# A change to a kernel

A Trainium2 kernel in Tile. Each change is traced through the code before it is run; then its result is given, and at the end why.

## The inputs

From the reference program:

~~~python
D_MODEL = 1024
BATCH = 1
SEQ = 512
DEPTH = 2
FOX_HEADS = 8
FOX_HEAD_DIM = 64
DIFF_HEADS = 4
DIFF_HEAD_DIM = 64
DIFF_V_DIM = 2 * DIFF_HEAD_DIM
FOX_WIDTH = FOX_HEADS * FOX_HEAD_DIM
DIFF_WIDTH = DIFF_HEADS * DIFF_V_DIM
MIX_WIDTH = FOX_WIDTH + DIFF_WIDTH
D_FF = 2816
Q_BLOCK = 128
ROPE_THETA = 10000.0
NORM_EPS = 1e-5
FFN_RES_WEIGHT = 0.5
IN_SPLITS = [FOX_WIDTH, FOX_WIDTH, FOX_WIDTH, FOX_HEADS,
             2 * DIFF_HEADS * DIFF_HEAD_DIM, 2 * DIFF_HEADS * DIFF_HEAD_DIM, DIFF_WIDTH]
IN_COLS = int(sum(IN_SPLITS))
IN_OFFSETS = [int(v) for v in np.cumsum(IN_SPLITS)[:-1]]
CHUNK = 64
RMS_EPS = 1e-6
M_HEADS = 4
M_HEAD_DIM = D_MODEL // 4
M_WIDTH = M_HEADS * M_HEAD_DIM
CONV_K = 4
P_GROUPS = 4
P_WINDOWS = (2, 4, 8, 16)
P_GROUP_DIM = D_MODEL // 4
P_WIDTH = P_GROUPS * P_GROUP_DIM
A_IN = 3 * M_WIDTH + 2 * M_HEADS + 2 * P_WIDTH
A_OUT_IN = M_WIDTH + P_WIDTH
C_HEADS = 8
QK_NOPE = 128
QK_ROPE = 64
QK_HEAD = QK_NOPE + QK_ROPE
V_HEAD = 128
def setup_inputs(seed=0):
    out = dict(first_inputs(seed))
    for name, value in second_inputs(seed + 1).items():
        if name != "x":
            out[name + "_2"] = value
    return out
def setup_inputs(seed=0):
    import zlib
    import numpy as np
    out = dict(_drawn_inputs(seed))
    spreads = {}
    factors = {'ffn1_norm': 3.072,
     'lambda_q2': 3.473,
     'diff_subln': 2.718,
     'ffn2_norm': 4.394,
     'a_norm_g_2': 2.756,
     'a_conv_b_2': 2.892,
     'a_head_norm_g_2': 7.653,
     'a_skip_2': 8.0,
     'c_norm_g_2': 8.0,
     'c_q_norm_g_2': 8.0,
     'c_kv_norm_g_2': 8.0,
     'c_qn_g_2': 8.0,
     'c_kn_g_2': 8.0}
    for name, (base, spread) in spreads.items():
        noise = np.random.default_rng([zlib.crc32(name.encode()), seed]).standard_normal(out[name].shape)
        drawn = base * np.exp(spread * noise) if base else spread * noise
        out[name] = __import__('jax').numpy.asarray(drawn.astype(out[name].dtype))
    for name, factor in factors.items():
        out[name] = (out[name] * factor).astype(out[name].dtype)
    return out
~~~

## The kernel

This version passes the check below. Parts that the changes do not touch are left out, as marked.

~~~python
import math
from contextlib import ExitStack
import numpy as np
import concourse.bass as bass
import concourse.tile as tile
from concourse import bass_utils, mybir
from concourse._compat import with_exitstack
F32 = mybir.dt.float32
F32R = mybir.dt.float32r
I32 = mybir.dt.int32
AF = mybir.ActivationFunctionType
ALU = mybir.AluOpType
ENG = mybir.EngineType
S = 512
D = 1024
KD = D // 128
DFF = 2816
KF = DFF // 128
KH = KF // 2
NB = S // 128
BIG = 1.0e30
TRI = [0, 512, 896, 1152]
TRI_N = 1280
WINDOWS = (2, 4, 8, 16)
TWO_PI = 2.0 * math.pi
class VecTable:
    def __init__(self):
        self.cols = {}
        self.items = []
        self.n = 0
    def add(self, name, n):
        self.cols[name] = self.n
        self.items.append(name)
        self.n += n
VT = VecTable()
# ... lines 36 to 52 left out
CONSTS = {}
_at = 0
for _n, _w in (
    ("ident", 128), ("maskT", 128), ("late", 128), ("chunk", 128), ("sel8", 8), ("sel16", 16), ("sel2", 4), ("rcnt", 4 * 16), ("cols", 8),
    ("tri", S), ("cos", S), ("sin", S), ("reset", S),
):
    CONSTS[_n] = (_at, _w)
    _at += _w
NCONST = _at
NSMALL = CONSTS["tri"][0]
def const_table():
    f = np.float32
    t = np.zeros((128, NCONST), f)
    def put(name, a, rows=128):
        o, w = CONSTS[name]
        t[:rows, o : o + w] = a
# ... lines 69 to 71 left out
    put("late", late)
    put("tri", np.concatenate([np.zeros((128, S - 128)), late], 1))
    put("chunk", np.where(p[None, :] // 64 > p[:, None] // 64, -BIG, 0.0))
    put("maskT", np.where(p[:, None] > p[None, :], -BIG, 0.0))
# ... lines 76 to 85 left out
    put("sel2", np.tile([1.0, 0.0, 0.0, 1.0], (128, 1)))
# ... lines 87 to 100 left out
PLAN = """
# ... lines 102 to 117 left out
PLAN_C = """
# ... lines 119 to 129 left out
class Weights:
    CH = 1024
    HF = 1024
    def __init__(self, nc, dram, raw_pool, pool):
        self.nc, self.dram, self.raw_pool, self.pool = nc, dram, raw_pool, pool
        self.blocks = []
        self.made = []
        self.at = 0
        self.loaded = 0
        self.halves = 0
        self.raw = {}
        self.hl = {}
        self.total = dram.shape[0] * self.CH
    def load_first(self):
        for c in range(2):
            t = self.raw_pool.tile([128, self.CH], F32, name=f"wr{c}", tag="wraw")
            self.raw[c] = t
            self.loaded += 1
            for s in self.pieces(c):
                self.nc.sync.dma_start(t[:, s], self.dram[c][:, s])
                yield
    def pieces(self, h):
        n = self.HF // 4 if h < 2 else self.HF
        return [slice(i, i + n) for i in range(0, self.HF, n)]
    def load_to(self, n):
        while self.loaded < min(n, self.dram.shape[0]):
            c = self.loaded
            t = self.raw_pool.tile([128, self.CH], F32, name=f"wr{c}", tag="wraw")
            self.nc.sync.dma_start(t, self.dram[c])
            self.raw[c] = t
            self.loaded += 1
    def split_to(self, n):
        per = self.CH // self.HF
        while self.halves < min(n, self.dram.shape[0] * per):
# ... lines 164 to 166 left out
            hi = self.pool.tile([128, self.HF], F32R, name=f"wh{h}", tag="whi")
            lo = self.pool.tile([128, self.HF], F32R, name=f"wl{h}", tag="wlo")
# ... lines 169 to 186 left out
        def get(k):
            o = start + k * width
            h, c = divmod(o, self.HF)
            assert c + width <= self.HF, (key, segs, c)
            hi, lo = self.hl[h]
            return hi[:, c : c + width], lo[:, c : c + width]
        return get
    def ahead(self):
        self.split_to(self.split_ahead)
@with_exitstack
def model(ctx: ExitStack, tc: tile.TileContext, a, out, weights_out, stop=None):
    nc = tc.nc
    V, A, G, PE = nc.vector, nc.scalar, nc.gpsimd, nc.tensor
    ctx.enter_context(tc.manual_schedule(engines={ENG.PE, ENG.SP}))
    cpool = ctx.enter_context(tc.tile_pool(name="cpool", bufs=1))
    gp = ctx.enter_context(tc.tile_pool(name="gp", bufs=1))
    wide = ctx.enter_context(tc.tile_pool(name="wide", bufs=1))
    rawp = ctx.enter_context(tc.tile_pool(name="rawp", bufs=3))
    wp = ctx.enter_context(tc.tile_pool(name="wp", bufs=3))
    ps_pool = ctx.enter_context(tc.tile_pool(name="psp", bufs=8, space=bass.MemoryType.PSUM))
    counter = [0]
    def nm(s):
        counter[0] += 1
        return f"{s}_{counter[0]}"
    NG = 61
    def T(s="t", w=S):
        return gp.tile([128, w], F32, name=nm(s), tag="g", bufs=NG)
    def R(s="r", w=S):
        return gp.tile([128, w], F32R, name=nm(s), tag="g", bufs=NG)
    def L(s, dt=F32):
        return gp.tile([128, TRI_N], dt, name=nm(s), tag="long", bufs=4)
    def C(s, w=8):
        return gp.tile([128, w], F32, name=nm(s), tag="col", bufs=40)
    def PS(s="ps"):
        return ps_pool.tile([128, S], F32, name=nm(s), tag="ps")
    def f(t):
        return t.bitcast(F32)
    vec = cpool.tile([128, VT.n], F32, name="vec")
    cst = cpool.tile([128, NSMALL], F32, name="cst")
    x = [cpool.tile([128, S], F32, name=f"x{k}") for k in range(KD)]
# ... lines 227 to 235 left out
    def const(name, rows=128):
        o, w = CONSTS[name]
        return cst[:rows, o : o + w]
    def col(name, k=0, rows=128):
        o = VT.cols[name] + k
        return vec[:rows, o : o + 1]
    def table(name):
        t = T(name)
        o, w = CONSTS[name]
        nc.sync.dma_start(t, a["consts"][:, o : o + w])
        return t
    ident = const("ident")
    ones = cpool.tile([128, 128], F32R, name="ones")
# ... lines 249 to 254 left out
    def act(out, in_, func, **kw):
        name = tables.get(func)
        if name is not None and name != loaded["set"]:
            by = A.preload_act_table_set(name).ins
            for i in loaded["users"]:
                order(by, i)
            loaded.update(set=name, by=by, users=[])
        ins = A.activation(out, in_, func, **kw).ins
        if name is not None:
            order(ins, loaded["by"])
            loaded["users"].append(ins)
        return ins
    def order(later, earlier):
        tc.add_manual_dep(later, earlier.name, mybir.DependencyInfo(mybir.DependencyClass.NoSync, mybir.DependencyReason.DATA), reason="table")
    start = []
    def mm3(ps, w, m, start, stop):
        PE.matmul(ps, w[0], m[0], start=start, stop=False)
        PE.matmul(ps, w[0], m[1], start=False, stop=False)
        PE.matmul(ps, w[1], m[0], start=False, stop=stop)
    def split(src, s="s", hi=None, lo=None, eng=V, heng=A):
        hi = R(s + "h") if hi is None else hi
        lo = R(s + "l") if lo is None else lo
        if heng is G:
            G.tensor_scalar(hi, src, 1.0, 1.0, ALU.mult, ALU.mult)
        else:
            act(hi, src, AF.Copy)
        eng.tensor_tensor(lo, src, f(hi), op=ALU.subtract)
        return hi, lo
    def colsums(ps, *srcs):
        for t in range(NB):
            for i, o in enumerate(srcs):
                PE.matmul(ps[:, t : t + 1], o[:, t * 128 : (t + 1) * 128], one_at(o), start=i == 0, stop=i == len(srcs) - 1)
        return ps[:, :NB]
    def one_at(o):
        b = o.base_partition()
        return f(ones[b : b + o.shape[0], 0:1])
    def rsqrt_cols(v):
        n = v.shape[-1]
        r, t = C("r", n), C("t", n)
        act(t, v, AF.Ln, scale=-2.0)
        act(r, t, AF.Exp, scale=-0.5)
        V.tensor_tensor(t, r, r, op=ALU.mult)
        V.tensor_tensor(t, t, v, op=ALU.mult)
        V.scalar_tensor_tensor(r, t, 1.5, r, op0=ALU.add, op1=ALU.mult)
        return r
    def half_mean(ps, n, eps):
        v = C("v", NB)
        V.tensor_scalar(v, ps, -0.5 / n, -0.5 * eps, ALU.mult, ALU.add)
        return v
    def spread(c):
        ps = PS("sp")
        for t in range(NB):
            PE.transpose(ps[:, t * 128 : (t + 1) * 128], c[:, t : t + 1].to_broadcast([128, 128]), ident)
        return ps
    class Norm:
        def __init__(self, gain, n, eps):
            self.gain, self.n, self.eps = gain, n, eps
            self.hl = []
            self.acc = None
        def add(self, src, k, square=True):
            hi, lo = R("nh"), R("nl")
            one = act(hi, src, AF.Copy, scale=self.gain(k))
            two = V.scalar_tensor_tensor(lo, src, self.gain(k), f(hi), op0=ALU.mult, op1=ALU.subtract).ins
            self.hl.append((hi, lo))
            if square:
                self.square(src, k)
            return one, two
        def square(self, src, k):
            sq = T("sq")
            act(sq, src, AF.Square)
            if self.acc is None:
                self.acc = sq
            else:
                eng = V if k == KD - 1 else G
                eng.tensor_tensor(self.acc, self.acc, sq, op=ALU.add)
        def squares(self):
            sq = [T("sq") for _ in range(KD)]
            for k in range(KD):
                act(sq[k], x[k], AF.Square)
                if k > 1:
                    (V if k % 2 else G).tensor_tensor(sq[k % 2], sq[k % 2], sq[k], op=ALU.add)
            V.tensor_tensor(sq[0], sq[0], sq[1], op=ALU.add)
            self.acc = sq[0]
        def sums(self):
            self.v = half_mean(colsums(PS("cs"), self.acc), self.n, self.eps)
            self.cols = rsqrt_cols(self.v)
        def finish(self):
            self.rstd = T("rstd")
            act(self.rstd, spread(self.cols), AF.Copy)
            return self.rstd
        def rc(self, t):
            return self.cols[:, t : t + 1]
    def mtile(blk, hl, ps=None, ks=None, first=True, last=True, nk=None):
        ps = PS("mt") if ps is None else ps
        ks = list(range(len(hl))) if ks is None else ks
        for i, k in enumerate(ks):
            mm3(ps, blk(k), hl[k], start=first and i == 0, stop=last and i == len(ks) - 1)
        return ps
    def pair_first(b0, b1, hl):
        p0, p1 = PS("pf"), PS("pf")
        n = len(hl)
        mtile(b0, hl, p0, range(n - 1), last=False)
        mtile(b1, hl, p1, range(n - 1), last=False)
        mtile(b0, hl, p0, [n - 1], first=False)
        mtile(b1, hl, p1, [n - 1], first=False)
        return p0, p1
    def pair_of_one(b, hl):
        ps = PS("pf"), PS("pf")
        for k, m in enumerate(hl):
            w = b(k)
            for i, p in enumerate(ps):
                mm3(p, [t[:, i * 128 : (i + 1) * 128] for t in w], m, start=k == 0, stop=k == len(hl) - 1)
        return ps
    def ffn(nrm, kgu, kdn, l, nxt):
        rst = [None]
        def weights(j):
            return ws.take((kgu, l), 0, KD, [(j * 128, 128)]), ws.take((kgu, l), 0, KD, [(DFF + j * 128, 128)])
        def hidden(pg, pu):
            z, u = T("z"), T("u")
            V.tensor_tensor(z, pg, rst[0], op=ALU.mult)
            act(z, z, AF.Silu)
            V.tensor_tensor(u, pu, rst[0], op=ALU.mult)
            V.tensor_tensor(u, z, u, op=ALU.mult)
            return split(u, "hid")
        def first_two():
            p0 = pair_of_one(ws.take((kgu, l), 0, KD, [(0, 128), (DFF, 128)]), nrm.hl)
            if nrm.acc is None:
                nrm.squares()
            b1 = weights(1)
            pg = mtile(b1[0], nrm.hl)
            nrm.sums()
            pu = mtile(b1[1], nrm.hl)
            rst[0] = nrm.finish()
            h = [hidden(*p0), hidden(pg, pu)]
            ws.ahead()
            return h
        def gate_up(j):
            b = weights(j)
            r = hidden(mtile(b[0], nrm.hl), mtile(b[1], nrm.hl))
            ws.ahead()
            return r
        def down(m, half, hid):
            b = ws.take((kdn, l), half * KH * 128, KH, [(m * 128, 128)])
            ps = mtile(b, hid)
            V.scalar_tensor_tensor(x[m], ps, 0.5, x[m], op0=ALU.mult, op1=ALU.add)
            if half == 1:
                nxt.add(x[m], m)
            ws.ahead()
# ... lines 403 to 412 left out
    def vecgain(name):
        return lambda k: col(name, k)
    def finish_early():
        for k in range(KD):
            nc.sync.dma_start(out[:, k, :], x[k])
# ... lines 418 to 430 left out
    def rotate(ps, cos, sin):
        t1, t2 = T("t1"), T("t2")
        for j in range(4):
            act(t2[32 * j : 32 * j + 32], ps[32 * (j ^ 1) : 32 * (j ^ 1) + 32], AF.Copy)
        V.tensor_tensor(t1, ps, cos, op=ALU.mult)
        G.tensor_tensor(t2, t2, sin, op=ALU.mult)
        V.tensor_tensor(t1, t1, t2, op=ALU.add)
        return t1
    NAT = [0, 128, 384, 768]
    GROUPS = [[0], [1], [2, 3]]
    class Attention:
        def __init__(self, comps, scale, v, dv, bias=None, mask=None, mask_r=None, lam=None):
            self.comps, self.scale, self.v, self.dv = comps, scale, v, dv
            self.bias, self.mask, self.mask_r, self.lam = bias, mask, mask_r, lam
            self.kscale = None
            self.P = []
            self.rs = []
        def scores(self, c):
            qk = self.comps[c]
            banks = {3: (PS("sc"), 0)}
            banks[2] = (PS("sc"), 0)
            p = PS("sc")
            banks[1], banks[0] = (p, 128), (p, 0)
            P = L("P")
            self.P.append(P)
            m, rs = C("m"), C("rs")
            self.rs.append(rs)
            for qb in range(NB):
                ps, o = banks[qb]
                n = (qb + 1) * 128
                for i, (q, k) in enumerate(qk):
                    PE.matmul(ps[:, o : o + n], q[:, qb * 128 : n], k[:, :n], start=i == 0, stop=i == len(qk) - 1 and self.mask_r is None)
                if self.mask_r is not None:
                    PE.matmul(ps[:, o + n - 128 : o + n], ident_r, self.mask_r, start=False, stop=True)
            for qb in range(NB):
                ps, o = banks[qb]
                n = (qb + 1) * 128
                s = ps[:, o : o + n]
                dst = P[:, NAT[qb] : NAT[qb] + n]
                mc, rc = m[:, qb : qb + 1], rs[:, qb : qb + 1]
                if self.kscale is None:
                    bias = self.bias[:, :n] if self.bias is not None else self.mask[:, S - n :]
                    V.tensor_tensor_reduce(dst, s, bias, -self.scale, 3.0e38, ALU.add, ALU.min, mc)
                    act(dst, dst, AF.Exp, bias=mc, scale=-1.0, accum_out=rc)
                else:
                    V.tensor_tensor_reduce(dst, s, self.kscale[:, :n], self.qscale(qb), -3.0e38, ALU.mult, ALU.max, mc)
                    V.tensor_scalar(mc, mc, -1.0, None, ALU.mult)
                    act(dst, dst, AF.Exp, bias=mc, accum_out=rc)
                V.reciprocal(rc, rc)
                if len(self.comps) == 1:
                    G.tensor_scalar(dst, dst, rc, 1.0, ALU.mult, ALU.mult)
                elif c == 1:
                    p0 = self.P[0][:, NAT[qb] : NAT[qb] + n]
                    G.tensor_scalar(dst, dst, rc, self.lam, ALU.mult, ALU.mult)
                    V.scalar_tensor_tensor(p0, p0, self.rs[0][:, qb : qb + 1], dst, op0=ALU.mult, op1=ALU.subtract)
        def transposes(self):
            P = self.P[0]
            self.PT = L("PTh", F32R), L("PTl", F32R)
            for grp in GROUPS:
                ps = PS("tr")
                o = 0
                for kb in grp:
                    for qb in range(kb, NB):
                        PE.transpose(ps[:, o : o + 128], P[:, NAT[qb] + kb * 128 : NAT[qb] + kb * 128 + 128], ident)
                        o += 128
                sl = slice(TRI[grp[0]], TRI[grp[0]] + o)
                split(ps[:, :o], hi=self.PT[0][:, sl], lo=self.PT[1][:, sl])
        def step(self, s):
            {"S": lambda: self.scores(0), "s": lambda: self.scores(1), "T": self.transposes, "P": self.pv, "Q": self.done2, "N": self.done3}[s]()
        def done2(self):
            pass
        def done3(self):
            pass
        def pv(self):
            ps = PS("pv")
            for kb in range(NB):
                sl = slice(TRI[kb], TRI[kb] + S - kb * 128)
                mm3(ps[: self.dv, kb * 128 :], self.v(kb), [t[:, sl] for t in self.PT], kb == 0, kb == NB - 1)
            self.o = ps
            self.done(ps)
    def thirds(q, k):
        return [(q[0], k[0]), (q[0], k[1]), (q[1], k[0])]
    def run_heads(heads, fills):
        prev = late = None
        for h, head in enumerate(heads):
            for c in range(len(head.comps)):
                head.scores(c)
                if c == 0:
                    if late is not None:
                        late.done2()
                    if prev is not None:
                        prev.transposes()
                for fn in fills[h][c]:
                    fn()
            if late is not None:
                late.done3()
            if prev is not None:
                prev.pv()
            for fn in fills[h][-1]:
                fn()
            late, prev = prev, head
        return late, prev
    lam_t = T("lam")
    nc.sync.dma_start(lam_t, a["lam"].rearrange("p a b -> p (a b)"))
    lam_s = cpool.tile([128, 4], F32, name="lam_s")
    lam_c = [cpool.tile([128, 1], F32, name=f"lam{l}") for l in range(2)]
    def lambdas():
        scr = T("lams")
        for i in range(4):
            V.tensor_tensor_reduce(scr[:, :64], lam_t[:, 128 * i : 128 * i + 64], lam_t[:, 128 * i + 64 : 128 * i + 128], 1.0, 0.0, ALU.mult, ALU.add, lam_s[:, i : i + 1])
        act(lam_s, lam_s, AF.Exp)
        for l in range(2):
            init = 0.8 - 0.6 * math.exp(-0.3 * l)
            V.scalar_tensor_tensor(lam_c[l], lam_s[:, 2 * l : 2 * l + 1], init, lam_s[:, 2 * l + 1 : 2 * l + 2], op0=ALU.add, op1=ALU.subtract)
    sel8 = cpool.tile([128, 8], F32R, name="sel8")
    ident_r = cpool.tile([128, 128], F32R, name="ident_r")
    sel16 = cpool.tile([128, 16], F32R, name="sel16")
    sel2 = cpool.tile([128, 4], F32R, name="sel2")
    chunk_r = cpool.tile([128, 128], F32R, name="chunk_r")
    late_r = cpool.tile([128, 128], F32R, name="late_r")
    def small_constants():
        for t, src in ((sel8, const("sel8")), (ident_r, ident), (sel16, const("sel16")), (sel2, const("sel2")), (chunk_r, const("chunk")), (late_r, const("late"))):
            one = act(t, src, AF.Copy)
            if start:
                order(one, start[0])
    def stacked_weights(src, n, at, name):
        w = T(name, KD * n).rearrange("p (k n) -> p k n", n=n)
        nc.sync.dma_start(w, src)
        m = at + n
        s = wide.tile([128, KD * m], F32R, name=nm(name), tag="stacked")
        G.memset(f(s), 0.0)
        s = s.rearrange("p (k n) -> p k n", n=m)
        split(w, hi=s[:, :, :n], lo=s[:, :, at:])
        return s
    def stacked(ps, w, n, at, hl, ks):
        for k in ks:
            hi, lo = hl[k]
            both = lambda: PE.matmul(ps[: at + n], w[:, k, :], hi, start=k == 0, stop=k == KD - 1)
            if k == 0:
                both()
            PE.matmul(ps[:n], w[:, k, :n], lo, start=False, stop=False)
            if k > 0:
                both()
    def residual(x_m, ps):
        V.tensor_tensor(x_m, ps, x_m, op=ALU.add)
    def mixer(nrm, l, nxt):
        key = ("w_in", l)
        lam_init = 0.8 - 0.6 * math.exp(-0.3 * l)
        fq, fk, dq, dk = [None] * 4, [None] * 4, [None] * 4, [None] * 4
        fv, dv = {}, {}
        o = [None] * KD
        st = {}
        gw = stacked_weights(a["ffw"][l], 8, 32, "ffw")
        st["tri"], cos, sin = table("tri"), table("cos"), table("sin")
        def blk(c0):
            return ws.take(key, 0, KD, [(c0, 128)])
        def halves(r):
            return slice(64 * r, 64 * r + 64), slice(64 - 64 * r, 128 - 64 * r)
        def operands(dst, i, z):
            if dst is fq or dst is dq:
                dst[i] = R("q"), R("q")
                for r in range(2):
                    own, other = halves(r)
                    split(z[own], hi=dst[i][r][own], lo=dst[i][r][other], eng=G, heng=A)
            else:
                dst[i] = R("k"), R("k"), R("kl")
                for r in range(2):
                    own, other = halves(r)
                    split(z[own], hi=dst[i][r][own], lo=dst[i][2][own], eng=G, heng=A)
                for r in range(2):
                    own, other = halves(r)
                    act(dst[i][r][other], z[own], AF.Copy)
        def pair(q, k, r):
            own, _ = halves(r)
            return [(q[r], k[r]), (q[r][own], k[2][own])]
        def plain(dst, i, ps):
            z = T("z")
            V.tensor_tensor(z, ps, st["rst"], op=ALU.mult)
            operands(dst, i, z)
        def rope(dst, i, ps):
            t = rotate(ps, st["cos"], st["sin"])
            return lambda: operands(dst, i, t)
        def project(dst, i, c0, evict):
            hold = {}
            def part(j):
                def go():
                    if j == 0:
                        hold["b"], hold["p"] = blk(c0), PS("mt")
                    mtile(hold["b"], nrm.hl, hold["p"], ks=(2 * j, 2 * j + 1), first=j == 0, last=j == 3)
                    if j == 3:
                        hold["later"] = evict(dst, i, hold["p"])
                        ws.ahead()
                return go
            return [part(j) for j in range(4)] + [lambda: hold["later"] and hold["later"]()]
        def stack(dst, t, i, ps):
            dst[t, i] = R("vs")
            s = dst[t, i].rearrange("p (h c d) -> p h c d", c=2, d=64)
            src = ps.rearrange("p (h d) -> p h d", d=64)
            act(s[:, :, 0], src, AF.Copy, scale=st["rc"](t))
            V.scalar_tensor_tensor(s[:, :, 1], src, st["rc"](t), f(s[:, :, 0]), op0=ALU.mult, op1=ALU.subtract)
        def apart(dst, t, i, ps):
            dst[t, i] = R("vs")
            hi, lo = dst[t, i][:, :256], dst[t, i][:, 256:]
            act(hi, ps, AF.Copy, scale=st["rc"](t))
            V.scalar_tensor_tensor(lo, ps, st["rc"](t), f(hi), op0=ALU.mult, op1=ALU.subtract)
        def values(dst, i, c0, evict):
            hold = {}
            def part(t):
                def go():
                    if t == 0:
                        hold["b"] = ws.take(key, 0, KD, [(c0 + 256 * i, 256)])
                    ps = PS("v")[:, :256]
                    for k in range(KD):
                        mm3(ps, [y[:, t * 128 : (t + 1) * 128] for y in nrm.hl[k]], hold["b"](k), k == 0, k == KD - 1)
                    evict(dst, t, i, ps)
                    if t % 2:
                        ws.ahead()
                return go
            return [part(t) for t in range(NB)]
        def gates(ps):
            t = T("ff")[:8]
            act(t, ps[32:40], AF.Copy)
            V.tensor_tensor(t, ps[:8], t, op=ALU.add)
            V.tensor_tensor(t, t, st["rst"][:8], op=ALU.mult)
            V.tensor_scalar(t, t, col(("forget_bias", l), 0, 8), None, ALU.add)
            log_sigmoid(t, 8)
            cum = T("cum")[:8]
            V.tensor_tensor_scan(cum, t, t, 0.0, ALU.add, ALU.bypass)
            cr = R("cr")
            G.memset(f(cr)[:40], 0.0)
            split(cum, hi=cr[0:8], lo=cr[32:40])
            st["cr"] = cr
        def fox_bias(h):
            ps = PS("cb")
            PE.matmul(ps, sel8[:40, h : h + 1].to_broadcast([40, 128]), st["cr"][:40], start=True, stop=True)
            nb = T("nb")
            act(nb, ps, AF.Copy)
            return nb
        class Fox(Attention):
            def __init__(self, h):
                self.h = h
                super().__init__([None], 0.125, None, 64, mask_r=late_r)
            def scores(self, c):
                i, r = divmod(self.h, 2)
                self.comps = [pair(fq[i], fk[i], r)]
                self.bias = fox_bias(self.h)
                super().scores(c)
            def pv(self):
                ps = PS("pv")
                n, c = divmod(self.h, 4)
                for kb in range(NB):
                    sl = slice(TRI[kb], TRI[kb] + S - kb * 128)
                    v, d = fv[kb, n][:, 128 * c : 128 * c + 128], ps[:, kb * 128 :]
                    both = lambda: PE.matmul(d, v, self.PT[0][:, sl], start=kb == 0, stop=kb == NB - 1)
                    if kb == 0:
                        both()
                    PE.matmul(d[:64], v[:, :64], self.PT[1][:, sl], start=False, stop=False)
                    if kb > 0:
                        both()
                i, r = divmod(self.h, 2)
                rows = slice(64 * r, 64 * r + 64)
                if r == 0:
                    o[i] = R("oh"), R("ol")
                t = T("fo")
                act(t[rows], ps[64:], AF.Copy)
                V.tensor_tensor(t[rows], ps[:64], t[rows], op=ALU.add)
                split(t[rows], hi=o[i][0][rows], lo=o[i][1][rows], eng=G)
        class Diff(Attention):
            def __init__(self, h):
                self.h = h
                super().__init__([None, None], 0.125, None, 128, mask=st["tri"], lam=lam_c[l])
            def scores(self, c):
                self.comps[c] = pair(dq[self.h], dk[self.h], c)
                n, r = divmod(self.h, 2)
                self.v = lambda kb: [dv[kb, n][:, at : at + 128] for at in (128 * r, 256 + 128 * r)]
                super().scores(c)
            def done(self, ps):
                self.y = T("dy")
                act(self.y, ps, AF.Copy)
                self.sq = T("dsq")
                act(self.sq, ps, AF.Square)
            def done2(self):
                self.r = rsqrt_cols(half_mean(colsums(PS("cs"), self.sq), 128, 1e-5))
            def done3(self):
                V.scalar_tensor_tensor(self.y, self.y, st["subln"], spread(self.r), op0=ALU.mult, op1=ALU.mult)
                o[4 + self.h] = split(self.y, "od")
        p0, p1 = pair_first(blk(0), blk(512), nrm.hl)
        pg = PS("ff")
        stacked(pg, gw, 8, 32, nrm.hl, range(4))
        nrm.sums()
        stacked(pg, gw, 8, 32, nrm.hl, range(4, KD))
        st["rst"] = nrm.finish()
        st["rc"] = nrm.rc
        gates(pg)
        plain(fq, 0, p0)
        plain(fk, 0, p1)
        if l == 0:
            lambdas()
        st["subln"] = C("subln", 1)
        V.tensor_scalar(st["subln"], col(("diff_subln", l)), 1.0 - lam_init, None, ALU.mult)
        st["cos"], st["sin"] = T("cosr"), T("sinr")
        V.tensor_tensor(st["cos"], cos, st["rst"], op=ALU.mult)
        V.tensor_tensor(st["sin"], sin, st["rst"], op=ALU.mult)
        def wout_a(m):
            def go():
                b = ws.take(("w_out", l), 0, 4, [(m * 128, 128)])
                residual(x[m], mtile(b, o[:4], ks=range(4)))
                ws.ahead()
            return go
        work, heads = {}, {}
        for i in range(2):
            work[f"fv{i}"] = values(fv, i, 1024, stack)
            work[f"dv{i}"] = values(dv, i, 2568, apart)
        for i in range(4):
            work[f"fq{i}"] = project(fq, i, 128 * i, plain)
            work[f"fk{i}"] = project(fk, i, 512 + 128 * i, plain)
            work[f"dq{i}"] = project(dq, i, 1544 + 128 * i, rope)
            work[f"dk{i}"] = project(dk, i, 2056 + 128 * i, rope)
            heads[f"D{i}"] = Diff(i)
        for h in range(8):
            heads[f"F{h}"] = Fox(h)
        for m in range(KD):
            work[f"w{m}"] = [wout_a(m)]
        for token in PLAN.split():
            name, _, i = token.partition(".")
            if name in heads:
                heads[name].step(i)
            else:
                work[name][int(i or 0)]()
        last = heads["D3"]
        blks = {}
        def part_b(m, ks, ps=None):
            if m not in blks:
                blks[m] = ws.take(("w_out", l), 512, 4, [(m * 128, 128)])
            b = blks[m]
            return mtile(lambda k: b(k - 4), o, ps, ks=ks, first=4 in ks, last=7 in ks)
        pss = [part_b(0, [4, 5, 6])]
        last.done2()
        pss += [part_b(m, [4, 5, 6]) for m in (1, 2)]
        last.done3()
        pss += [part_b(m, [4, 5, 6]) for m in (3, 4)]
        for m in range(KD):
            if m < 5:
                part_b(m, [7], pss[m])
            else:
                pss.append(part_b(m, [4, 5, 6, 7]))
            residual(x[m], pss[m])
            nxt.add(x[m], m)
            ws.ahead()
    class ChainedNorm(Norm):
        def __init__(self, g1, g2):
            super().__init__(g2, D, 1e-6)
            self.g1 = g1
            self.acc1 = None
        def add(self, src, k):
            sq = T("sq")
            act(sq, src, AF.Square)
            if self.acc1 is None:
                self.acc1 = sq
            else:
                G.tensor_tensor(self.acc1, self.acc1, sq, op=ALU.add)
            V.tensor_scalar(src, src, self.g1(k), None, ALU.mult)
            super().add(src, k)
        def sums(self):
            self.cols1 = rsqrt_cols(half_mean(colsums(PS("cs"), self.acc1), D, 1e-5))
            t = C("t", NB)
            V.tensor_tensor(t, self.cols1, self.cols1, op=ALU.mult)
            V.tensor_tensor(t, colsums(PS("cs"), self.acc), t, op=ALU.mult)
            self.cols = rsqrt_cols(half_mean(t, D, 1e-6))
            V.tensor_tensor(self.cols, self.cols, self.cols1, op=ALU.mult)
        def finish(self):
            r1 = T("rstd1")
            act(r1, spread(self.cols1), AF.Copy)
            for k in range(KD):
                G.tensor_tensor(x[k], x[k], r1, op=ALU.mult)
            return super().finish()
    def angles():
        cols = const("cols")
        pi = gp.tile([128, S], I32, name=nm("pos"), tag="g", bufs=NG)
        nc.sync.dma_start(pi, a["pos"][0].partition_broadcast(128))
        ang, k, kh = T("ang"), T("kk"), T("kh")
        V.tensor_copy(ang, pi)
        V.tensor_scalar(ang, ang, cols[:, 0:1], None, ALU.mult)
        magic = 12582912.0
        V.tensor_scalar(k, ang, 1.0 / TWO_PI, cols[:, 1:2], ALU.mult, ALU.add)
        V.tensor_scalar(k, k, magic, None, ALU.add)
        V.tensor_scalar(k, k, magic, None, ALU.subtract)
        V.tensor_scalar(kh, k, 1.0 / 4096.0, magic, ALU.mult, ALU.add)
        V.tensor_scalar(kh, kh, magic, 4096.0, ALU.subtract, ALU.mult)
        V.tensor_tensor(k, k, kh, op=ALU.subtract)
        c1 = math.floor(TWO_PI * 512) / 512
        c2 = math.floor((TWO_PI - c1) * 2.0**21) / 2.0**21
        c3 = TWO_PI - c1 - c2
        for c in (c1, c2, c3):
            for t in (kh, k):
                V.scalar_tensor_tensor(ang, t, -c, ang, op0=ALU.mult, op1=ALU.add)
        V.tensor_scalar(ang, ang, cols[:, 2:3], None, ALU.add)
        lim = float(np.nextafter(np.float32(math.pi), np.float32(0)))
        V.tensor_scalar(ang, ang, lim, -lim, ALU.min, ALU.max)
        act(ang, ang, AF.Sin)
        cos, sin = T("cosp"), T("sinp")
        for j in range(4):
            d, sn, cs = slice(32 * j, 32 * j + 32), slice(64 * (j // 2), 64 * (j // 2) + 32), slice(64 * (j // 2) + 32, 64 * (j // 2) + 64)
            act(cos[d], ang[cs], AF.Copy)
            act(sin[d], ang[sn], AF.Copy, scale=1.0 if j % 2 else -1.0)
        return cos, sin
    def layer_a(nrm, nxt):
        key = ("a_w_in_2", 0)
        st = {}
        yb, ya = [None] * KD, [None] * KD
        reset = table("reset")
        maskT_r = R("maskTr", 128)
        act(maskT_r, const("maskT"), AF.Copy)
        gw = stacked_weights(a["agw"], 48, 64, "agw")
        def blk(c0):
            return ws.take(key, 0, KD, [(c0, 128)])
        def scaled(ps, s):
            z = T(s)
            V.tensor_tensor(z, ps, st["rst"], op=ALU.mult)
            return z
        def pool_mix(i, ps):
            g = i // 2
            w = WINDOWS[g]
            xs = scaled(ps, "xp")
            s = xs
            for sh in (1, 2, 4, 8)[: g + 1]:
                t = T("pw")
                G.tensor_tensor(t[:, sh:], s[:, sh:], s[:, : S - sh], op=ALU.add)
                G.tensor_copy(t[:, :sh], s[:, :sh])
                s = t
            G.tensor_tensor(s[:, : w - 1], s[:, : w - 1], const("rcnt")[:, g * 16 : g * 16 + w - 1], op=ALU.mult)
            G.tensor_scalar(s, s, 1.0 / w, 1.0, ALU.mult, ALU.mult)
            G.tensor_tensor(s, s, xs, op=ALU.subtract)
            return split(s, "mix", eng=G, heng=G)
        def pool_out(g, mix, zs):
            for m in range(2):
                b = ws.take(("a_pool_w_2", (0, g)), 0, 2, [(m * 128, 128)])
                ps = mtile(b, mix[2 * g : 2 * g + 2])
                i = 2 * g + m
                V.scalar_tensor_tensor(zs[i], ps, col("a_pool_scale_2", i), zs[i], op0=ALU.mult, op1=ALU.mult)
                yb[i] = split(zs[i], "yb")
        def silu(ps, fn=AF.Silu):
            z = scaled(ps, "zs")
            act(z, z, fn)
            return z
        mix, zs = [None] * KD, [None] * KD
# ... lines 877 to 882 left out
        p5 = mtile(blk(3080 + 5 * 128), nrm.hl)
        st["rst"] = nrm.finish()
        for i, p in ((6, p6), (7, p7), (4, p4), (5, p5)):
            mix[i] = pool_mix(i, p)
# ... lines 887 to 896 left out
        V.tensor_tensor(ig, ps[32:48], ig, op=ALU.add)
        V.tensor_tensor(lf, lf, st["rst"][:16], op=ALU.mult)
        V.tensor_scalar(lf, lf, col("b_f", 0, 16), None, ALU.add)
        V.tensor_tensor(ig, ig, st["rst"][:16], op=ALU.mult)
        V.tensor_scalar(ig, ig, col("b_i", 0, 16), None, ALU.add)
        log_sigmoid(lf, 16)
# ... lines 903 to 923 left out
        def head_x(h):
# ... lines 925 to 927 left out
            for i in (2 * h, 2 * h + 1):
                z = scaled(mtile(blk(i * 128), nrm.hl), "xm")
                hd.xm.append(split(z, "xm"))
                y = T("xc")
                act(y, z, AF.Identity, bias=col("a_conv_b_2", i), scale=col(("a_conv_w_2", 3), i))
                for j in range(1, 4):
                    V.scalar_tensor_tensor(y[:, j:], z[:, : S - j], col(("a_conv_w_2", 3 - j), i), y[:, j:], op0=ALU.mult, op1=ALU.add)
# ... lines 935 to 954 left out
        def head_scores(hd):
            h = hd.h
            W = L("W")
            hd.P = L("Ph", F32R), L("Pl", F32R)
            for sb in range(NB):
                n = S - sb * 128
                pb = PS("xb")
                r = h * 4 + sb
                PE.matmul(pb[:, :n], sel16[:48, r : r + 1].to_broadcast([48, 128]), xr[:48, sb * 128 :], start=True, stop=False)
                PE.matmul(pb[:, :128], ident_r, maskT_r, start=False, stop=True)
                w = W[:, TRI[sb] : TRI[sb] + n]
                act(w, pb[:, :n], AF.Exp, bias=bcol[:, 16 * sb + r : 16 * sb + r + 1])
                ps = PS("sT")
                for k in range(2):
# ... lines 969 to 972 left out
        def head_num(hd):
            num = [PS("num") for _ in range(2)]
            den, pe = PS("den"), PS("em")
            PE.matmul(pe, sel16[:48, 4 * hd.h : 4 * hd.h + 1].to_broadcast([48, 128]), em[:48], start=True, stop=True)
            emb = T("emb")
            act(emb, pe, AF.Copy)
# ... lines 979 to 1003 left out
        def head_om(hd):
            hd.om = []
            for i in (2 * hd.h, 2 * hd.h + 1):
                hd.om.append(silu(mtile(blk(1024 + i * 128), nrm.hl), AF.Sigmoid))
                ws.ahead()
        def head_zm(hd):
            hd.zm = []
            for i in (2 * hd.h, 2 * hd.h + 1):
                hd.zm.append(silu(mtile(blk(2056 + i * 128), nrm.hl)))
                ws.ahead()
        def head_norm(hd):
            hd.r = rsqrt_cols(half_mean(colsums(PS("cs"), hd.sq), 256, 1e-6))
        def head_out(hd):
            r = spread(hd.r)
            for m in range(2):
                i = 2 * hd.h + m
                y = hd.y[m]
                V.scalar_tensor_tensor(y, y, col("a_head_norm_g_2", i), r, op0=ALU.mult, op1=ALU.mult)
                V.scalar_tensor_tensor(y, hd.xc[m], col("a_skip_2", i), y, op0=ALU.mult, op1=ALU.add)
                G.tensor_tensor(y, y, hd.zm[m], op=ALU.mult)
                ya[i] = split(y, "ya")
        def wout(m, r0, ops):
            b = ws.take(("a_w_out_2", 0), r0 * 128, len(ops), [(m * 128, 128)])
            residual(x[m], mtile(b, ops))
            ws.ahead()
# ... lines 1029 to 1066 left out
    def layer_c(nrm, cos, sin):
        key = ("c_w_in_2", 0)
        H = 8
        q, k, qr, qsq, ksq_, rows_, rqk, kb_, z, o = ([None] * H for _ in range(10))
        rsq, v = [None] * 4, [None] * 4
        def blk(segs, nk=KD, name=key, r0=0):
            return ws.take(name, r0, nk, segs)
        def cblk(c0):
            return blk([(c0, 128)])
        def zproj(h):
            hold = {}
            def first():
                hold["b"], hold["p"] = cblk(704 + 128 * h), PS("z")
                mtile(hold["b"], nrm.hl, hold["p"], ks=range(4), last=False)
            def second():
                mtile(hold["b"], nrm.hl, hold["p"], ks=range(4, KD), first=False)
                z[h] = T("z")
                V.tensor_tensor(z[h], hold["p"], nrm.rstd, op=ALU.mult)
                act(z[h], z[h], AF.Silu)
                ws.ahead()
            return [first, second]
# ... lines 1088 to 1100 left out
        SQ = 192.0**0.5
# ... lines 1102 to 1156 left out
        def gained(ps, g, s):
            hi, lo = R(s + "h"), R(s + "l")
            act(hi, ps, AF.Copy, scale=g)
            V.scalar_tensor_tensor(lo, ps, g, f(hi), op0=ALU.mult, op1=ALU.subtract)
            sq = T("sq")
            act(sq, ps, AF.Square)
            return hi, lo, sq
        def key_(h):
            k[h] = gained(mtile(blk([(h * 256, 128)], 2, ("c_w_ukv_2", 0)), nkv.hl), col("kn_nope"), "k")
            ksq_[h] = split(k[h][2], "ksq", eng=G, heng=G)
        def nope(h):
            q[h] = gained(mtile(blk([(h * 192, 128)], 3, ("c_w_uq_2", 0)), nq.hl), qgain, "q")
            rows = slice(64 * (h % 2), 64 * (h % 2) + 64)
            G.tensor_tensor(q[h][2][rows], q[h][2][rows], rsq[h // 2][rows], op=ALU.add)
            qsq[h] = split(q[h][2], "qsq", eng=G, heng=G)
            ws.ahead()
        def rot(p):
            segs = [((2 * p + r) * 192 + 128, 64) for r in range(2)]
            ps = mtile(blk(segs, 3, ("c_w_uq_2", 0)), nq.hl)
            rsq[p] = T("rsq")
            act(rsq[p], ps, AF.Square)
            t = rotate(ps, cos, sin)
            for r in range(2):
                a_, b_ = slice(64 * r, 64 * r + 64), slice(64 - 64 * r, 128 - 64 * r)
                qr[2 * p + r] = R("qr")
                split(t[a_], hi=qr[2 * p + r][a_], lo=qr[2 * p + r][b_])
        def sums(h):
            ps = PS("qk")
            for i, (s_, j) in enumerate(((s_, j) for j, sq in ((0, qsq[h]), (1, ksq_[h])) for s_ in sq)):
                PE.matmul(ps[:2], sel2[:, 2 * j : 2 * j + 2], s_, start=i == 0, stop=i == 3)
            rows_[h] = T("qkr")
            act(rows_[h][:2], ps[:2], AF.Copy)
        def stats(h):
            ps = PS("qkc")
            for t in range(NB):
                PE.transpose(ps[:, 2 * t : 2 * t + 2], rows_[h][:2, t * 128 : (t + 1) * 128], ident[:2, :2])
            v_ = C("v", 2 * NB)
            V.scalar_tensor_tensor(v_, ps[:, : 2 * NB], -0.5, B, op0=ALU.mult, op1=ALU.add)
            rqk[h] = rsqrt_cols(v_)
        def key_scale(h):
            kb_[h] = T("kb")
            act(kb_[h], spread(rqk[h][:, 1 : 2 * NB : 2]), AF.Copy)
        class Mla(Attention):
            def __init__(self, h):
                self.h = h
                super().__init__([None], None, None, 128, mask_r=chunk_r)
            def scores(self, c):
                h = self.h
                p, r = divmod(h, 2)
                rows = slice(64 * r, 64 * r + 64)
                self.comps[0] = thirds(q[h], k[h]) + [(qr[h], kr[0]), (qr[h][rows], kr[1][rows])]
                self.kscale = kb_[h]
                self.qscale = lambda qb: rqk[h][:, 2 * qb : 2 * qb + 1]
                self.v = lambda kb: [t[:, (kb % 2) * 256 + r * 128 : (kb % 2) * 256 + r * 128 + 128] for t in v[p][kb // 2]]
                super().scores(c)
            def done(self, ps):
                t = z[self.h]
                V.tensor_tensor(t, ps, t, op=ALU.mult)
                o[self.h] = split(t, "o", eng=G)
        blks = {}
        def wout(m, ks, ps=None, last=True):
            g = ks[0] // 4
            if (m, g) not in blks:
                blks[m, g] = ws.take(("c_w_out_2", 0), g * 512, 4, [(m * 128, 128)])
            b = blks[m, g]
            ps = mtile(lambda i: b(i - 4 * g), o, ps, ks=ks, first=ks[0] % 4 == 0, last=last)
            if last:
                residual(x[m], ps)
                ws.ahead()
            return ps
        pss = {}
        def part_b(m):
            pss[m] = wout(m, [4, 5, 6], last=False)
# ... lines 1230 to 1293 left out
    at = 0
# ... lines 1295 to 1308 left out
    per = Weights.CH // 128
# ... lines 1310 to 1312 left out
    def put(name, v):
        v = np.asarray(v, np.float32)
        n = v.size // 128
        if n == 0:
            t[: v.size, VT.cols[name]] = v
        else:
            t[:, VT.cols[name] : VT.cols[name] + n] = v.reshape(n, 128).T
# ... lines 1320 to 1337 left out
N_CHUNKS = 423
# ... lines 1339 to 1353 left out
def kernel(_stop=None, _prog=None, **inputs):
# ... lines 1355 to 1359 left out
    a = {n: nc.dram_tensor(n, v.shape, mybir.dt.from_np(v.dtype), kind="ExternalInput").ap() for n, v in arrays.items()}
    a["W"] = nc.dram_tensor("W", (N_CHUNKS, 128, Weights.CH), F32, kind="ExternalInput").ap()
    out = nc.dram_tensor("out_0_dram", (128, KD, S), F32, kind="ExternalOutput").ap()
# ... lines 1363 to 1372 left out
~~~

## The check

Each version is built for the chip and then run in the instruction-level simulator with its race detector on. The run must end, and the outputs must be finite and agree with the reference within bounds. A version can fail by a data race, a semaphore race, a deadlock, NaN or inf, wrong values, a read of memory that it has not written, or a refusal by the build. The simulator fills memory that was never written with NaN and refuses most reads of bytes that still belong to an earlier tile. Tile gives a tile its slot at its first write; tiles of one tag take their slots in the order in which the code first writes them, while other ready work may be reordered; a deadlock over slots is found when the kernel is built.

## Change 1, to the kernel above

~~~diff
--- before.py
+++ after.py
@@ -669,11 +669,10 @@
         class Fox(Attention):
             def __init__(self, h):
                 self.h = h
-                super().__init__([None], 0.125, None, 64, mask_r=late_r)
+                super().__init__([None], 0.125, None, 64, mask=st["tri"])
             def scores(self, c):
                 i, r = divmod(self.h, 2)
-                self.comps = [pair(fq[i], fk[i], r)]
-                self.bias = fox_bias(self.h)
+                self.comps = [pair(fq[i], fk[i], r) + [(sel8[:40, self.h : self.h + 1].to_broadcast([40, S]), st["cr"][:40])]]
                 super().scores(c)
             def pv(self):
                 ps = PS("pv")
~~~

### Trace

1. The diff has one hunk, with two edits in `Fox`.
- `__init__`: `mask_r=late_r` becomes `mask=st["tri"]`. This touches the mask matmul in `scores`, the DVE bias operand, and the lifetime of the "g" tile `tri`.
- `scores`: the `fox_bias` call goes (PSUM tile `cb`, SBUF tile `nb`). A third (q, k) pair joins `comps`: stationary `sel8[:40, h:h+1].to_broadcast([40, S])`, moving `st["cr"][:40]`, written into the "sc" banks.

2. Shapes of the new matmul. `PE.matmul(ps[:, o : o + n], q[:, qb * 128 : n], k[:, :n], ...)`.
- qb=0: n=128, lhsT [40,128], rhs `cr[:40, :128]`, out `p[:, 0:128]`.
- qb=1: n=256, lhsT columns 128:256, out `p[:, 128:384]`.
- qb=3: n=512, lhsT columns 384:512, out a whole bank of 512 fp32.
K=40 on both operands, M=128, N≤512. Slices stay within S=512.

3. Is the operand legal? Both are F32R in SBUF, starting at partition 0. After slicing, the step-0 pattern names column h 128 times, so it stays inside `sel8`'s 8 columns for h=0..7. The resulting access equals `to_broadcast([40, 128])` of the removed matmul, provided slicing a step-0 dim adds offset 0. The printed lines do not show how the builder slices a broadcast view; this is a small open risk.

4. Flags. `len(qk)` is now 3 and `mask_r is None`, so `start=i == 0` and `stop=i == 2`. The mask matmul is skipped. Does sharing bank `p` between qb=0 and qb=1 break accumulation? The Trainium skill, PSUM — Partial Sum Buffer, states that a first matmul clears the bank's written-bits, not its data, and that matmuls complete in program order. The qb=0 group finishes all three matmuls before qb=1's `start=True`, so its data in columns 0:128 is kept. The new matmul adds onto bits set by i=0 on all four quadrants (M=128).

5. Neighbours on PE. The sequence per qb is:
- i=0: `(q[r], k[r])`, K=128, rows 0-127.
- i=1: `(q[r][own], k[2][own])`, K=64, `own = slice(64 * r, 64 * r + 64)`.
- i=2: the new one, K=40, partitions 0-39.
With K=40 the tile covers row groups 0-1, a 64-row tile at row 0. For r=0 (h=0,2,4,6), i=1 sits at rows 0-63, the same row tile as i=2, so queue order serves. For r=1 (h=1,3,5,7), i=1 sits at rows 64-127 and i=2 at rows 0-63. These are two different row tiles of one tiling mode, back to back, both writing `ps[:, o : o + n]` on 128 partitions.

6. Does anything separate them? The Trainium skill, TensorE: Matmul & The Clock Gate, states that matmuls in distinct row groups run concurrently, starting about 4 ns apart. The PSUM page states that different row tiles cannot access one bank at once, that software must synchronise them, and that such writes raise a collision. Tile gives two PE instructions queue order only, and the loop `for i, (q, k) in enumerate(qk)` has no instruction between i=1 and i=2. Before the change, the follower of i=1 was `ident_r` with K=128, which spans all rows and conflicts with both halves. That full-array neighbour is removed. The collision falls at qb=0 of the first odd Fox head and repeats for qb=1..3 of all four odd heads.

7. Values. Before: min-reduce over `-scale * (s + late_block + nb)`, with `nb = sel8[:, h]ᵀ·cr`. After: s already holds the same product over `cr[:, :n]`, and the bias is `self.mask[:, S - n :]`, since `self.bias` is None. `tri` is 384 zero columns then `late`. For n=128 the slice is 384:512, all `late`; for n=512 it is 384 zeros and `late` on the diagonal block. The sum is the same up to fp32 rounding order.

8. Writers before reads. `st["tri"]` is loaded by `table("tri")` at the top of `mixer`, before `heads[f"F{h}"] = Fox(h)`. `cr[:40]` is covered by `G.memset(f(cr)[:40], 0.0)` and the split in `gates`, called before the PLAN loop. `sel8` comes from `small_constants`. Every new read has its writer.

9. Slots. Each Fox head drops one "ps" tile and one "g" tile. `tri` is read by Diff up to D3's scores, and `cr` was read at the same step before. PLAN (lines 102 to 117), the `sel8` contents and the call of `small_constants` are left out, so the order of F7 against D3 is not traced. Removing 8 `nb` tiles lowers pressure on the 61 slots, which makes a slot deadlock unlikely. `late_r` is still written and now unread, which is harmless.

10. Weighing. Values, writers and flags close. The build risk of step 3 is unsupported by printed lines. The fault of steps 5-6 is structural and present on every schedule, because PE is under `manual_schedule` and keeps the written order. The expected first failure is a PSUM bank conflict between the rows 64-127 matmul and the new rows 0-39 matmul in the first odd Fox head, reported as a data race.

Verdict before the run: it fails with a data race (chance of passing: 24 in 100).

### Result

The version failed with a data race.

~~~text
PsumBankConflict: PSUM bank conflict (core 0): PE WRITE(sc_273_3125) and the earlier PE WRITE(sc_273_3125) both use PSUM bank 1, partitions 0-31, and nothing orders them: the earlier instruction is PE instruction #1942 and engine PE is only synchronized with PE instructions through #1856. PSUM collision: two Tensor Engine matmuls from different row tiles (stationary operands at SBUF partitions 64 and 0, tiling mode 64x128) write the same PSUM bank quadrant (partitions 0-127 and 0-127) without ordering. The PE array runs different row tiles of one tiling mode concurrently; on trn2 this is NRT error 1004 (PSUM_COLLISION) at 4 or more fp32 columns per matmul and silently wrong sums at 1-2 columns.
Prior Instruction I-3130 :  PE Matmult wait:S[Pool_49]>=17 out=[dt.float32@sc_273_3125_set:[[512, 128], [1, 128]]] in=[dt.float32r@kl_231_2694_set+32768:[[512, 64], [1, 128]], dt.float32r@q_227_2685_set+32768:[[512, 64], [1, 128]]] start_tensor_calc=False stop_tensor_calc=False tile_size=(64, 128) tile_position=(64, 0) 
Current Instruction I-3131 :  PE Matmult out=[dt.float32@sc_273_3125_set:[[512, 128], [1, 128]]] in=[dt.float32r@cr_224_2678_set:[[512, 40], [1, 128]], dt.float32r@sel8_114_set+1:[[8, 40], [0, 128]]] start_tensor_calc=False stop_tensor_calc=True tile_size=(64, 128) tile_position=(0, 0) 
~~~

## Trying a fix

Steps 5 and 6 found it: I-3130 is the `kl`/`q` pair at rows 64-127, I-3131 the `cr`/`sel8` one at row 0, both into `sc_273_3125`. The added matmul must span every row; reordering fails.

~~~diff
--- before.py
+++ after.py
@@ -658,5 +658,5 @@
             V.tensor_tensor_scan(cum, t, t, 0.0, ALU.add, ALU.bypass)
             cr = R("cr")
-            G.memset(f(cr)[:40], 0.0)
+            G.memset(f(cr), 0.0)
             split(cum, hi=cr[0:8], lo=cr[32:40])
             st["cr"] = cr
@@ -673,5 +673,5 @@
             def scores(self, c):
                 i, r = divmod(self.h, 2)
-                self.comps = [pair(fq[i], fk[i], r) + [(sel8[:40, self.h : self.h + 1].to_broadcast([40, S]), st["cr"][:40])]]
+                self.comps = [pair(fq[i], fk[i], r) + [(sel8[:, self.h : self.h + 1].to_broadcast([128, S]), st["cr"])]]
                 super().scores(c)
             def pv(self):
~~~

With K=128 the added matmul spans all rows, as the `ident_r` one did, so no half-row matmul meets another row tile. The memset now zeroes rows 40-127 of `cr`, and `act` copies all 128 rows of `sel8`; the added products are zero if those rows are finite, which is likely. No tile is added. Left-out lines keep two risks open: the lifetime of `tri` in PLAN and values. Both look small. Chance of passing: 88 in 100.

The patched version passed the check.

The run confirms that the patch cures the collision with values in bounds; it was not run on a chip. The memset hunk was not run alone. Finite `sel8` rows from 40 on and the PLAN order were guesses at left-out lines. "must span every row" is too strong. The cost is the 40-row form of the product. No other printed place needs mending.

## Why change 1 failed

The deciding rule stands in the message and in the Trainium skill, PSUM — Partial Sum Buffer: different row tiles must not write one bank without synchronisation. Before the change the K=64 matmul was followed by the K=128 `ident_r` mask matmul, and the K=40 product went to its own `cb` tile.

A run on the chip would fail as well: message and page agree on error 1004 at 4 or more fp32 columns, and these matmuls write 128.

The trace in hindsight. Steps 5 and 6 decided it. The result answers step 3's doubt in part: the build accepted the sliced broadcast, and `[[8, 40], [0, 128]]` shows step 0 at offset 1 for qb=0, whose slice starts at 0. The patched version slices a broadcast of `sel8` in the same way at qb=1..3 and its values agree, which settles the rest. The message also shows h=1 as the first odd head met. Step 5's 64-row tile for K=40 was inferred; `tile_size=(64, 128)` confirms it. The call that runs step 8's writer of `sel8`, and step 9's order of F7 against D3, rest on left-out lines; the build found no slot deadlock. Step 7's values were not compared with the reference in the failing version, since the run stopped at the conflict; the patched version keeps `mask=st["tri"]` and agrees with the reference.

To carry over. When a matmul with K of 64 or less is added to a PSUM accumulation group, list the start partition and K of each matmul that writes the same bank, neighbouring or not, for every value of the index that picks the rows, across the border to the next group in the same bank too. Two different row tiles of one tiling mode must not write the same 32-partition quadrant of one bank with nothing between them but queue order; here making the added matmul span all rows was enough.
